# A change to a kernel

A Trainium2 kernel in Tile for eight cores. Each change is traced through the code before it is run; then its result is given, and at the end why.

## The inputs

From the reference program:

~~~python
D_MODEL = 2048
BATCH = 1
SEQ = 512
DEPTH = 1
SGU_WIDTH = D_MODEL // 2
SGU_CHUNK = 128
SGU_GROUPS = 8
SGU_GROUP_DIM = SGU_WIDTH // SGU_GROUPS
HY_WIDTH = D_MODEL // 2
HY_ORDER = 2
HY_SHORT = 3
HY_EMB = 33
HY_BANDS = (HY_EMB - 1) // 2
HY_FILTER_HIDDEN = 64
HY_DIRS = 2
HY_DECAY_TARGET = 1e-2
HY_FAST_DECAY = 0.3
HY_SLOW_DECAY = 1.5
HY_FILTER_INIT_SCALE = 0.05
N_BRANCHES = 2
D_FF = 4 * D_MODEL
IN_WIDTH = 2 * SGU_WIDTH + (HY_ORDER + 1) * HY_WIDTH + N_BRANCHES * D_MODEL
N_MOD = 6
DEEPNORM_ALPHA = (2.0 * DEPTH) ** 0.25
DEEPNORM_BETA = (8.0 * DEPTH) ** -0.25
LN_EPS = 1e-5
kernel_name = "hybrid_gmlp_hyena_deepnorm_adaln_block"
~~~

The reference program's inputs, by name, type and shape, before any split over the cores:

~~~text
x: bfloat16 [1, 512, 2048]
c: bfloat16 [1, 2048]
w_ada: bfloat16 [1, 2048, 12288]
b_ada: bfloat16 [1, 12288]
w_in: bfloat16 [1, 2048, 9216]
b_in: bfloat16 [1, 9216]
sgu_ln_g: bfloat16 [1, 1024]
sgu_ln_b: bfloat16 [1, 1024]
sgu_w: bfloat16 [1, 8, 128, 128]
sgu_b: bfloat16 [1, 8, 128]
hy_conv_w: bfloat16 [1, 3, 3072]
hy_conv_b: bfloat16 [1, 3072]
hy_w1: bfloat16 [1, 33, 64]
hy_b1: bfloat16 [1, 64]
hy_w2: bfloat16 [1, 64, 64]
hy_b2: bfloat16 [1, 64]
hy_freq: bfloat16 [1, 64]
hy_w3: bfloat16 [1, 64, 4096]
hy_skip: bfloat16 [1, 2, 1024]
w_branch_a: bfloat16 [1, 1024, 2048]
w_branch_b: bfloat16 [1, 1024, 2048]
w_o: bfloat16 [1, 2048, 2048]
b_o: bfloat16 [1, 2048]
ln1_g: bfloat16 [1, 2048]
ln1_b: bfloat16 [1, 2048]
w_m1: bfloat16 [1, 2048, 8192]
b_m1: bfloat16 [1, 8192]
w_m2: bfloat16 [1, 8192, 2048]
b_m2: bfloat16 [1, 2048]
ln2_g: bfloat16 [1, 2048]
ln2_b: bfloat16 [1, 2048]
~~~

## The kernel

This version passes the check below. Parts that the changes do not touch are left out, as marked.

~~~python
import math
from contextlib import contextmanager
import ml_dtypes
import numpy as np
import concourse.bass as bass
import concourse.tile as tile
from concourse import mybir
BF = mybir.dt.bfloat16
F32 = mybir.dt.float32
ACT = mybir.ActivationFunctionType
ALU = mybir.AluOpType
AX = mybir.AxisListType
GROUPS = [list(range(8))]
AXES = ("core_a", "core_b", "hbm")
L = 512
ALPHA = 2.0 ** 0.25
EPS = 1e-5
MAGIC = 1.5 * 2.0 ** 23
def input_shard_spec():
    return {
        "x": (None, AXES, None),
        "c": (None, AXES),
# ... lines 23 to 39 left out
def _split3(a):
    a = a.astype(np.float32)
    hi = a.astype(ml_dtypes.bfloat16)
    r = a - hi.astype(np.float32)
    mid = r.astype(ml_dtypes.bfloat16)
    lo = (r - mid.astype(np.float32)).astype(ml_dtypes.bfloat16)
    return hi, mid, lo
def _tiles(m):
    return np.ascontiguousarray(m.reshape(-1, 128, m.shape[1]).transpose(1, 0, 2))
def _constants():
    bf = ml_dtypes.bfloat16
# ... lines 51 to 73 left out
    eye = np.eye(128, dtype=np.float32)
    return dict(fdft=fdft, idft=idft, kdft=kdft, feats=np.ascontiguousarray(feats), win=win, eye=eye.astype(bf))
def kernel(tc, ins, outs):
    nc = tc.nc
    class Ordered:
        def __init__(self, eng, names):
            self.eng, self.names = eng, names
        def __getattr__(self, n):
            f = getattr(self.eng, n)
            if n not in self.names:
                return f
            return lambda *a, **k: tc.keep_in_program_order(f(*a, **k))
    v = Ordered(nc.vector, ("tensor_copy", "tensor_tensor", "tensor_scalar", "scalar_tensor_tensor", "tensor_reduce",
                            "reciprocal", "memset"))
    s = Ordered(nc.scalar, ("activation", "copy", "dma_start"))
    pool = Ordered(nc.gpsimd, ("tensor_scalar", "tensor_tensor"))
    pe = Ordered(nc.tensor, ("matmul", "transpose"))
    K = {n: nc.inline_tensor(a, name="const_" + n) for n, a in _constants().items()}
    I = {n: a for n, a in ins.items()}
    out = outs[0]
    dma = Ordered(nc.sync, ("dma_start",)).dma_start
    with tc.sbuf_pool(name="sb", bufs=1) as sb, tc.psum_pool(name="ps", bufs=1) as pp:
        def T(shape, dt=F32, name=None, tag=None):
            return sb.tile(list(shape), dt, name=name, tag=tag or name)
        def acc(name):
            return pp.tile([128, 512], F32, name=name, tag="acc", bufs=3)
        def ch(name):
            return pp.tile([128, 512], F32, name=name, tag="ch", bufs=3)
        turn = [0]
        def any_acc(name):
            turn[0] += 1
            return (acc, ch)[turn[0] % 2](name)
        def sm(name, shape=(128, 512), dt=F32):
            return pp.tile(list(shape), dt, name=name, tag="sm", bufs=2)
        def pinned(ins):
            seen = nc.cur_bb.bb.instructions
            at = next(i for i in range(len(seen) - 1, -1, -1) if seen[i] is ins)
            prev = next((i for i in reversed(seen[:at]) if i.engine == ins.engine), None)
            if prev is not None:
                tc.add_manual_dep(ins, prev.name, mybir.DependencyInfo(mybir.DependencyClass.NoSync, mybir.DependencyReason.DATA),
                                  reason="program order")
        @contextmanager
        def block(outs_, n, name):
            with tc.collective(replica_groups=GROUPS, shared_outs=outs_, sems=n, stream=name) as cc:
                for sig in cc.barrier_signals:
                    pinned(sig)
                yield cc
        def send(cc, i, dst, src, sync, pat, form="repeat"):
            inc = cc.remote_dma_broadcast_einops(dst, src, remote_sem=cc.sems[i], **{form: pat})
            pinned(cc.last_trigger.ins)
            cc.wait_inc(cc.sems[i], inc, acquire=[sync])
        def xchg(dst, src, pat, name):
            with block([dst], 1, name) as cc:
                send(cc, 0, dst, src, cc.shared_outs[0], pat)
# ... lines 128 to 132 left out
        def load_wada1(i):
            dma(out=wada1[:, :, i * 1024:(i + 1) * 1024], in_=wav[:, :, i * 1024:(i + 1) * 1024])
# ... lines 135 to 163 left out
        KS = [2 * r + j for j in range(2) for r in range(8)]
        def load_win(k):
            dma(out=win[:, k], in_=w5[k * 128:(k + 1) * 128, 2:5, bass.ds(pid * 128, 128)])
        def load_gate(g, a, z):
            dma(out=wgt[:, g, a:z, :], in_=w4[:, g, a:z, bass.ds(pid * 256, 256)])
        def load_uv(g, a, z):
            dma(out=wuv[:, g, a:z, :], in_=wz[:, g, a:z, bass.ds(pid * 128, 128)])
# ... lines 171 to 178 left out
        XP = ((0, 1024), (1024, 2048), (2048, 4096), (4096, 6144), (6144, 8192))
        xall = [xz[:, a:z].rearrange("p (r f) -> p r f", r=8) for a, z in XP]
        def xk(k):
            q, o = (k // 2, k % 2) if k < 4 else (1 + k // 4, k % 4)
            return xall[q].rearrange("p r (k t) -> p k r t", t=64)[:, o]
        def xf(k):
            return ct[:, k * 512:(k + 1) * 512]
        wo = ct[:, 8192:12288].rearrange("p (k c) -> p k c", c=256)
        gt = ct[:, 12288:14336].rearrange("p (n a c) -> p n a c", n=4, c=128)
# ... lines 188 to 197 left out
        def warm(n):
            p = acc("warm")
            for _ in range(n):
                pe.matmul(p[:].rearrange("p (n c) -> p n c", n=4), ones[:], ones[:].unsqueeze(1).to_broadcast([128, 4, 128]), start=True, stop=True)
        def transpose_x(j):
            for k in range(8):
                pe.transpose(pxt[j][:, k * 64:(k + 1) * 64], xt[:, (8 * j + k) * 128:(8 * j + k + 1) * 128], eye[0:64, 0:64])
# ... lines 205 to 210 left out
        pc = pp.tile([128, 2], BF, name="pc", tag="ch", bufs=3)
        pe.transpose(pc[:, 0:2], crow[:], eye[0:2, 0:2])
        csil = T([128, 2], BF, "csil")
        s.activation(csil[:], pc[:, 0:2], ACT.Silu)
        transpose_x(0)
        v.tensor_copy(xto[:, 0, :], pxt[0][:])
        mods = T([128, 96], F32, "mods")
        fb = T([64, 3], F32, "fb")
        h1 = T([64, 512], F32, "h1", tag="q4")
        hl = T([64, 2, 512], BF, "hl", tag="q3")
        def sin_layer(p_in, b, nm, mid=None):
            y = T([64, 512], F32, "sy" + nm, tag=f"q{b}")
            v.tensor_scalar(y[:], p_in, fb[:, 2:3], fb[:, b:b + 1], ALU.mult, ALU.add)
            if mid:
                mid()
            n = T([64, 512], F32, "sn" + nm, tag="q2")
            v.tensor_scalar(n[:], y[:], MAGIC, MAGIC, ALU.add, ALU.subtract)
            v.tensor_tensor(y[:], y[:], n[:], ALU.subtract)
            return y
        def first_layer():
            pr0 = pp.tile([128, 4], BF, name="pr0", tag="ch", bufs=3)
            pe.transpose(pr0[0:64, 0:3], rowsf[:], eye[0:3, 0:3])
            col0 = T([64, 3], F32, "col0")
            v.tensor_copy(col0[:], pr0[0:64, 0:3])
            v.tensor_scalar(fb[:, 2:3], col0[:, 2:3], 1.0 / (2 * math.pi), None, ALU.mult)
            v.tensor_scalar(fb[:, 0:2], col0[:, 0:2], fb[:, 2:3], None, ALU.mult)
            p1 = acc("p1")
            for i in range(3):
                pe.matmul(p1[0:64, :], w1[:], feats[:, i, :], start=(i == 0), stop=(i == 2))
            return p1
        def first_sin(p1, mid):
            y1 = sin_layer(p1[0:64, :], 0, "1", mid)
            y1s.append(y1)
        y1s = []
        def second_layer():
            p2 = acc("p2")
            for i in range(2):
                pe.matmul(p2[0:64, :], w2r[:], hl[:, i, :], start=(i == 0), stop=(i == 1))
            return p2
        def modpart(lo, hi, wsl, nm, p=None, mid=None):
            n = hi - lo
            pm = p or any_acc("pm" + nm)
            for q in range(n):
                if mid and q == n // 2:
                    mid()
                for j in range(2):
                    pe.matmul(pm[:, q:q + 1], wsl(j, q), csil[:, j:j + 1], start=(j == 0), stop=(j == 1))
            part = T([128, n], F32, "mpart" + nm)
            s.copy(part[:], pm[:, 0:n])
            return part
        def modsum(al, lo, hi):
            v.tensor_reduce(mods[:, lo:hi], al.rearrange("p r f -> p f r"), AX.X, ALU.add)
            v.tensor_tensor(mods[:, lo:hi], mods[:, lo:hi], badc[:, lo:hi], ALU.add)
        pb = sm("pb", (128, 96), BF)
        badc = T([128, 96], F32, "badc")
        def bias():
            pe.transpose(pb[:], badar[:], eye[0:96, 0:96])
            v.tensor_copy(badc[:], pb[:])
            v.tensor_scalar(badc[:, 16:32], badc[:, 16:32], 1.0, None, ALU.add)
        def mpiece(h, nm, p=None, mid=None):
            return modpart(0, 16, lambda j, q: wada1[:, j, (q // 8 * 16 + 8 * h + q % 8) * 128:(q // 8 * 16 + 8 * h + q % 8 + 1) * 128], nm, p=p, mid=mid)
        mv = mods[:, 0:32].rearrange("p (s h k) -> p h s k", s=2, h=2)
        bav = badc[:, 0:32].rearrange("p (s h k) -> p h s k", s=2, h=2)
        def modsum1(h, al):
            v.tensor_reduce(mv[:, h], al[:].rearrange("p r (s k) -> p s k r", s=2), AX.X, ALU.add)
            v.tensor_tensor(mv[:, h], mv[:, h], bav[:, h], ALU.add)
        def modulate(k):
            v.tensor_scalar(xf(k).rearrange("p (r t) -> p r t", r=8), xk(k), mods[:, 16 + k:17 + k], mods[:, k:k + 1], ALU.mult, ALU.add)
# ... lines 279 to 305 left out
        def more(n=1):
            for _ in range(n):
                if small:
                    small.pop(0)()
# ... lines 310 to 352 left out
        dma(out=wbb, in_=I["w_branch_b"][0].rearrange("(k p) c -> p k c", p=128))
        wada2 = rt[:].rearrange("p (b j c) -> p b j c", b=4, j=2)
        wm1 = rt[:].rearrange("p (b k c) -> p b k c", b=4, k=16)
        l2r = T([128, 3, 256], BF, "l2r")
        def load_ada(a, z):
            for i in range(a, z):
                dma(out=wada2[:, i], in_=wav[:, :, 4096 + i * 2048:6144 + i * 2048])
        w3p = T([64, 2, 2, 128], BF, "w3p", tag="a3")
        def w3_sums():
            v.tensor_tensor(w3p[:, 0], w3[:, 0:2], w3[:, 2:4], ALU.add)
            v.tensor_tensor(w3p[:, 1], w3[:, 0:2], w3[:, 2:4], ALU.subtract)
        def filt(n):
            p = (acc if n == 2 else sm)(f"pg{n}")
            pe.matmul(p[:], h2f[:, n * 128:(n + 1) * 128], w3p[:].rearrange("h a b c -> h (a b c)"), start=True, stop=True)
            v.tensor_tensor(gt[:, n], p[:].rearrange("p (a c) -> p a c", c=128),
                            wind[:, n, :].unsqueeze(1).to_broadcast([128, 4, 128]), ALU.mult)
            if n == 0:
                v.scalar_tensor_tensor(gt[0:1, 0, 0:2, :], skr[:], 1.0 / 512.0, gt[0:1, 0, 0:2, :], ALU.mult, ALU.add)
        pacc = {g: ch(f"pin{g}") for g in (2, 3, 4)}
        pg0 = [acc(f"pgt0{j}") for j in range(2)]
        def inproj(k):
            for g in (2, 3, 4):
                pe.matmul(pacc[g][:], win[:, k, g - 2, :], xf(k), start=(k == 0), stop=(k == 15))
            for j in range(2):
                pe.matmul(pg0[j][:], wgt[:, 0, k, j * 128:(j + 1) * 128], xf(k), start=(k == 0), stop=(k == 15))
        def spectrum(kt):
            ps = [sm(f"psp{kt}{a}") for a in range(2)]
            for a in range(2):
                for ri in range(2):
                    for n in range(2):
                        pe.matmul(ps[a][:, ri * 256:(ri + 1) * 256], kdft[:, ri, a, n, kt * 128:(kt + 1) * 128],
                                  gt[:, 2 * a + n, 2 * ri:2 * ri + 2, :].rearrange("p a c -> p (a c)"), start=(n == 0), stop=(n == 1))
            se = T([128, 512], F32, f"se{kt}", tag="q3")
            s.copy(se[:], ps[0][:])
            for a, op in ((0, ALU.add), (1, ALU.subtract)):
                v.tensor_tensor(spec[:, kt + 2 * a].rearrange("p a b c -> p (a b c)"), se[:], ps[1][:], op)
        mal = [T([128, 8, 16], F32, f"mal1{h}") for h in range(2)]
        xown = T([128, 8, 2, 64], BF, "xown", tag="st1")
        with block([mal[0][:], mal[1][:]] + xall, 7, "in") as cc:
            send(cc, 1, xall[0], xto[:, 0, 0:128], xall[0], "R p f -> S p R f")
            send(cc, 0, mal[0][:], mpa[:], mal[0][:], "R p f -> S p R f")
            send(cc, 6, xall[1], xto[:, 0, 128:256], xall[1], "R p f -> S p R f")
            send(cc, 4, xall[2], xto[:, 0, 256:512], xall[2], "R p f -> S p R f")
            def first_tiles():
                modsum1(0, mal[0])
                modulate(0)
                modulate(1)
            first_tiles()
            first_sin(p1, None)
            s.activation(h1[:], y1s[0][:], ACT.Sin, scale=6.283185)
            s.copy(hl[:, 0, :], h1[:])
            for k in range(2, 8):
                modulate(k)
            v.tensor_tensor(hl[:, 1, :], h1[:], hl[:, 0, :], ALU.subtract)
            inproj(0)
            inproj(1)
            transpose_x(1)
            s.copy(xto[:, 1, 0:256], pxt[1][:, 0:256])
            inproj(2)
            inproj(3)
            p2 = second_layer()
            mpb1 = mpiece(1, "b1", sm("pmb1"))
            y2 = sin_layer(p2[0:64, :], 1, "2")
            h2f = T([64, 512], BF, "h2f", tag="a4")
            s.activation(h2f[:], y2[:], ACT.Sin, scale=6.283185)
            send(cc, 2, mal[1][:], mpb1[:], mal[1][:], "R p f -> S p R f")
            send(cc, 3, xall[3], xto[:, 1, 0:256], xall[3], "R p f -> S p R f")
            s.copy(xto[:, 1, 256:512], pxt[1][:, 256:512])
            send(cc, 5, xall[4], xto[:, 1, 256:512], xall[4], "R p f -> S p R f")
            for k in range(4, 8):
                inproj(k)
            modsum1(1, mal[1])
            for k in range(8, 12):
                modulate(k)
            w3_sums()
            for k in range(12, 16):
                modulate(k)
        load_ada(0, 2)
        wsT = T([128, 128], BF, "wsT")
        rsr = T([1, 128], F32, "rsr", tag="vsq")
        lbr = T([1, 128], F32, "lbr")
        cola = T([128, 21], F32, "cola")
        rb = T([128, 128], F32, "rb")
        def sgu_rows(i):
            if i == 0:
                pwt = sm("pwt", (128, 128), BF)
                pe.transpose(pwt[:], sgw[:], eye[:])
                s.copy(wsT[:], pwt[:])
            elif i == 1:
                prs = sm("prs")
                pe.matmul(prs[0:1, 0:128], ones[:, 0:1], wsT[:], start=True, stop=True)
                s.copy(rsr[:], prs[0:1, 0:128])
                s.copy(lbr[:], lbrb[:])
            elif i == 2:
                prb = sm("prb")
                pe.matmul(prb[:, 0:128], lbr[:], rsr[:], start=True, stop=False)
                pe.matmul(prb[:, 0:128], ones[0:1, :], sbrb[:], start=False, stop=True)
                s.copy(rb[:], prb[:, 0:128])
            else:
                pra = sm("pra", (128, 21), BF)
                pe.transpose(pra[:], rowsa[:], eye[0:21, 0:21])
                s.copy(cola[:], pra[:])
        for i in range(8, 16):
            inproj(i)
            if i == 9:
                filt(0)
                sgu_rows(0)
            if i == 10:
                filt(1)
                sgu_rows(1)
            if i == 11:
                filt(2)
                filt(3)
            if i == 12:
                spectrum(0)
            if i == 13:
                sgu_rows(2)
                sgu_rows(3)
            if i == 14:
                spectrum(1)
        zc = T([128, 3, 512], BF, "zc", tag="SZ")
        zps = [T([128, 514], F32, f"zp{g}", tag=f"z{g}") for g in range(3)]
        c0s = [T([128, 512], F32, f"cv{g}", tag=("q0", "q1", "q4")[g]) for g in range(3)]
        for g in range(3):
            v.memset(zps[g][:, 0:1], 0.0)
            v.memset(zps[g][:, 513:514], 0.0)
        def conv_a(g):
            s.activation(zps[g][:, 1:513], pacc[2 + g][:], ACT.Identity, bias=cola[:, 2 + g:3 + g])
            s.activation(c0s[g][:], zps[g][:, 0:512], ACT.Identity, bias=cola[:, 18 + g:19 + g], scale=cola[:, 9 + g:10 + g])
        def conv_v(g):
            zp, c0 = zps[g], c0s[g]
            v.scalar_tensor_tensor(c0[:], zp[:, 1:513], cola[:, 12 + g:13 + g], c0[:], ALU.mult, ALU.add)
            v.scalar_tensor_tensor(zc[:, g, :], zp[:, 2:514], cola[:, 15 + g:16 + g], c0[:], ALU.mult, ALU.add)
        ut = T([128, 4, 128], BF, "ut0", tag="b0")
        x1t = T([128, 4, 128], BF, "x1t", tag="b1")
        def fold(src):
            eo = T([128, 2, 256], BF, f"eo{src}", tag=("b2", "b3")[src])
            v.tensor_tensor(eo[:, 0, :], zc[:, src, 0:256], zc[:, src, 511:255:-1], ALU.add)
            v.tensor_tensor(eo[:, 1, :], zc[:, src, 0:256], zc[:, src, 511:255:-1], ALU.subtract)
            return eo
        def tok_major(src, dst, eo):
            p = sm(f"pzt{src}", (128, 512), BF)
            for n in range(4):
                pe.transpose(p[:, n * 128:(n + 1) * 128], eo[:, n // 2, n % 2 * 128:n % 2 * 128 + 128], eye[:])
            v.tensor_copy(dst[:].rearrange("p n c -> p (n c)"), p[:])
        gates = [[T([128, 512], BF, f"gate{g}{j}") for j in range(2)] for g in range(2)]
        pv = []
        def open_gate(g, j, p):
            s.activation(gates[g][j][:], p[:], ACT.Sigmoid, bias=cola[:, 5 + 2 * g + j:6 + 2 * g + j])
        def gate_steps():
            pv.append(acc("pv"))
            pe.matmul(pv[0][:].rearrange("p (n c) -> p n c", n=4), ones[0:1, :], vbr[:].unsqueeze(1).to_broadcast([1, 4, 128]),
                      start=True, stop=False, skip_group_check=True)
            for k in range(16):
                for n in range(4):
                    pe.matmul(pv[0][:, n * 128:(n + 1) * 128], xf(k)[:, n * 128:(n + 1) * 128], wuv[:, 1, k, :],
                              start=False, stop=(k == 15 and n == 3), skip_group_check=True)
                yield
            p = acc("pu")
            for k in range(16):
                pe.matmul(p[:], wuv[:, 0, k, :], xf(k), start=(k == 0), stop=(k == 15))
                if k == 15:
                    s.activation(uT[:], p[:], ACT.Gelu, bias=cola[:, 0:1])
                yield
            for j in range(2):
                p = acc(f"pgt1{j}")
                for k in range(16):
                    pe.matmul(p[:], wgt[:, 1, k, j * 128:(j + 1) * 128], xf(k), start=(k == 0), stop=(k == 15))
                    if k == 15:
                        open_gate(1, j, p)
                    yield
        steps = gate_steps()
        def fill(n):
            for _ in range(n):
                next(steps, None)
        conv_a(0)
        conv_v(0)
        eo = fold(0)
        open_gate(0, 0, pg0[0])
        conv_a(1)
        conv_a(2)
        open_gate(0, 1, pg0[1])
        uT = T([128, 512], BF, "uT", tag="a0")
        fill(13)
        tok_major(0, ut, eo)
        conv_v(1)
        eo = fold(1)
        fill(3)
        vg = T([128, 4, 128], F32, "vg", tag="q5")
        vst = T([128, 8], F32, "vst")
        vsq = T([128, 128], F32, "vsq")
        for n in range(4):
            s.activation(vg[:, n, :], pv[0][:, n * 128:(n + 1) * 128], ACT.Gelu, accum_out=vst[:, n:n + 1])
        for n in range(4):
            s.activation(vsq[:], vg[:, n, :], ACT.Square, accum_out=vst[:, 4 + n:5 + n])
        s.copy(wada2[0:1, 2:4, 0, 0:1], vst[0:1, 0:2].unsqueeze(2))
        load_ada(2, 4)
        vsa = T([128, 8, 8], F32, "vsa")
        with block([vsa[:], xown[:], yall[0], yall[1]], 4, "y") as cc:
            send(cc, 0, vsa[:], vst[:], vsa[:], "R p f -> S p R f")
            send(cc, 3, xown[:].rearrange("p r j t -> p r (j t)"),
                 xto[:].rearrange("p h (s q) -> p (h s) q", s=4), xown[:].rearrange("p r j t -> p r (j t)"),
                 "R p S f -> S p R f", "rearrange")
            yfs = [T([128, 4, 128], BF, f"yf{i}", tag=("b3", "a1")[i]) for i in range(2)]
            def forward(o, u):
                pf = [ch(f"pf{o}{i}") for i in range(2)]
                for i in range(2):
                    for kt in range(4):
                        for n in range(2):
                            pe.matmul(pf[i][:, kt * 128:(kt + 1) * 128], fdft[:, i, n, kt * 128:(kt + 1) * 128], u[:, 2 * i + n, :],
                                      start=(n == 0), stop=(n == 1))
                return pf
            def product(o, pf):
                uc = pf[0][:].rearrange("p (k c) -> p k c", c=128)
                us = pf[1][:].rearrange("p (k c) -> p k c", c=128)
                kr = spec[:, :, 0, o, :]
                ki = spec[:, :, 1, o, :]
                tmp = [T([128, 4, 128], BF, f"ct{i}", tag=f"q{i}") for i in range(4)]
                v.tensor_tensor(tmp[0][:], uc, kr, ALU.mult)
                v.tensor_tensor(tmp[3][:], uc, ki, ALU.mult)
                v.tensor_tensor(tmp[1][:], us, ki, ALU.mult)
                v.tensor_tensor(yfs[0][:], tmp[0][:], tmp[1][:], ALU.subtract)
                v.tensor_tensor(tmp[2][:], us, kr, ALU.mult)
                v.tensor_tensor(yfs[1][:], tmp[2][:], tmp[3][:], ALU.add)
            t2 = [T([128, 512], F32, f"cvt{i}", tag=f"z{i}") for i in range(2)]
            for i in range(2):
                pool.tensor_scalar(t2[i][:], zps[2][:, 1 + i:513 + i], cola[:, 14 + 3 * i:15 + 3 * i], None, ALU.mult)
                pool.tensor_tensor(zc[:, 2, :] if i else c0s[2][:], c0s[2][:], t2[i][:], ALU.add)
            pf = forward(0, ut)
            fill(3)
            tok_major(1, x1t, eo)
            product(0, pf)
            fill(13)
            pi = ch("pi0")
            for i in range(2):
                for n in range(2):
                    for kt in range(4):
                        c = (2 * i + n) * 128
                        pe.matmul(pi[:, c:c + 128], idft[:, i, kt, n * 128:(n + 1) * 128], yfs[i][:, kt, :], start=(kt == 0), stop=(kt == 3))
            ut1 = T([128, 4, 128], BF, "ut1", tag="b2")
            um = [T([128, 2, 256], BF, f"um{i}", tag=f"q{i}") for i in range(2)]
            pih = pi[:].rearrange("p (i c) -> p i c", i=2)
            xh = x1t[:].rearrange("p (i n) c -> p i (n c)", i=2)
            for i in range(2):
                v.tensor_tensor(um[i][:], pih, xh if i == 0 else xh[:, ::-1, :], ALU.mult)
            for i in range(2):
                v.tensor_tensor(ut1[:, 2 * i:2 * i + 2, :].rearrange("p n c -> p (n c)"), um[i][:, 0, :], um[i][:, 1, :], ALU.add)
            prw = sm("prw", (128, 16), BF)
            pe.transpose(prw[:, 0:15], rowsb[:], eye[0:15, 0:15])
            colb = T([128, 15], F32, "colb")
            v.tensor_copy(colb[:], prw[:, 0:15])
            fill(7)
            vs = T([128, 8], F32, "vs")
            v.tensor_reduce(vs[:], vsa[:].rearrange("p r f -> p f r"), AX.X, ALU.add)
            v.tensor_scalar(vs[:], vs[:], 1.0 / 1024.0, None, ALU.mult)
            vm2 = T([128, 4], F32, "vm2")
            v.tensor_tensor(vm2[:], vs[:, 0:4], vs[:, 0:4], ALU.mult)
            v.tensor_tensor(vm2[:], vs[:, 4:8], vm2[:], ALU.subtract)
            vr = T([128, 4], F32, "vr")
            v.tensor_scalar(vm2[:], vm2[:], EPS, None, ALU.add)
            s.activation(vm2[:], vm2[:], ACT.Sqrt)
            v.reciprocal(vr[:], vm2[:])
            vn = T([128, 4, 128], BF, "vn", tag="a2")
            for n in range(4):
                v.tensor_scalar(vn[:, n, :], vg[:, n, :], vs[:, n:n + 1], vr[:, n:n + 1], ALU.subtract, ALU.mult)
            pf = forward(1, ut1)
            product(1, pf)
            fill(9)
            pmx = sm("pmx")
            for n in range(4):
                pe.matmul(pmx[:, n * 128:(n + 1) * 128], vn[:, n, :], wsT[:], start=True, stop=True)
            mx = T([128, 4, 128], F32, "mx", tag="q4")
            v.scalar_tensor_tensor(mx[:], pmx[:].rearrange("p (n q) -> p n q", q=128), colb[:, 0:1],
                                   rb[:].unsqueeze(1).to_broadcast([128, 4, 128]), ALU.mult, ALU.add)
            ya = T([128, 512], BF, "ya", tag="a3")
            v.tensor_tensor(ya[:], mx[:].rearrange("p n q -> p (n q)"), uT[:], ALU.mult)
            send(cc, 1, yall[0], ya[:], yall[0], "R p f -> S p R f")
            fill(10)
            pi = ch("pi1")
            for i in range(2):
                for kt in range(4):
                    pe.matmul(pi[:, i * 256:(i + 1) * 256], yfs[i][:, kt, :], idft[:, i, kt, :], start=(kt == 0), stop=(kt == 3))
            yb = T([128, 512], BF, "yb", tag="b4")
            di = T([128, 256], F32, "di", tag="q2")
            s.copy(di[:], pi[:, 256:512])
            sd = T([128, 2, 256], F32, "sd", tag="q3")
            v.tensor_tensor(sd[:, 0, :], pi[:, 0:256], di[:], ALU.add)
            v.tensor_tensor(sd[:, 1, :], pi[:, 0:256], di[:], ALU.subtract)
            v.tensor_tensor(yb[:, 0:256], sd[:, 0, :], zc[:, 2, 0:256], ALU.mult)
            v.tensor_tensor(yb[:, 511:255:-1], sd[:, 1, :], zc[:, 2, 511:255:-1], ALU.mult)
            send(cc, 2, yall[1], yb[:], yall[1], "R p f -> S p R f")
            v.tensor_copy(wo[0:1, 0, 0:1], yb[0:1, 0:1])
            dma(out=wo, in_=I["w_o"][0].rearrange("(k p) c -> p k c", p=128))
        fill(1)
        p = any_acc("pmb")
        for q in range(48):
            if q % 6 == 0:
                fill(1)
            for j in range(2):
                pe.matmul(p[:, q:q + 1], wada2[:, q // 16, j, q % 16 * 128:(q % 16 + 1) * 128], csil[:, j:j + 1], start=(j == 0), stop=(j == 1))
        fill(64)
        mpb = T([128, 48], F32, "mpb")
        s.copy(mpb[:], p[:, 0:48])
        malb = T([128, 8, 48], F32, "malb", tag="mal")
        mixall = ct[:, 0:8192].rearrange("p (h r j f) -> p h r j f", h=2, r=8, j=2)
        qall = T([128, 2, 8, 2, 258], BF, "qall", tag="RD")
        stall = T([8, 2, 2, 512], BF, "stall", tag="SZ")
        malg = T([128, 8, 16], F32, "malg")
        ta = T([128, 2, 512], F32, "ta", tag="RJ")
        m1v = I["w_m1"][0].rearrange("(k p) c -> p k c", p=128)
        m2v = I["w_m2"][0].rearrange("(r f p) c -> p f r c", r=8, f=8)
        wm2 = et[:].rearrange("p (f r c) -> p f r c", f=8, r=8)
        def load_wm1(c):
            for q in range(2):
                dma(out=wm1[:, c, 8 * q:8 * q + 8, :], in_=m1v[:, 8 * q:8 * q + 8, c * 256:(c + 1) * 256])
        def bra(h):
            hs = slice(h * 256, (h + 1) * 256)
            for j in range(2):
                p = acc(f"pa{h}{j}")
                for k in range(8):
                    pe.matmul(p[:, 0:256], wba[:, k, j * 128:(j + 1) * 128], yall[0][:, k, hs], start=(k == 0), stop=(k == 7))
                v.tensor_tensor(ta[:, j, hs], p[:, 0:256], gates[0][j][:, hs], ALU.mult)
        lng = T([128, 32], F32, "lng")
        own = T([128, 4, 2], F32, "own")
        gall = T([128, 16], F32, "gall")
        ball = T([128, 16], F32, "ball")
        gown = T([128, 2], F32, "gown")
        gbo = T([128, 2], F32, "gbo")
        with block([mixall, qall[:], stall[:], malg[:], malb[:]], 12, "mid") as cc:
            send(cc, 11, malb[:], mpb[:], malb[:], "R p f -> S p R f")
            plr = sm("plr", (128, 32), BF)
            pe.transpose(plr[:], lrow[:], eye[0:32, 0:32])
            v.tensor_copy(lng[:], plr[:])
            bra(0)
            for h in range(2):
                hs = slice(h * 256, (h + 1) * 256)
                for j in range(2):
                    mix = T([128, 256], BF, f"mix{h}{j}", tag=f"b{2 * h + j}")
                    p = ch(f"pbh{h}{j}")
                    for k in range(8):
                        pe.matmul(p[:, 0:256], wbb[:, k, j * 128:(j + 1) * 128], yall[1][:, k, hs], start=(k == 0), stop=(k == 7))
                    tb = T([128, 256], F32, f"tb{j}", tag=("a2", "a4")[j])
                    v.tensor_tensor(tb[:], p[:, 0:256], gates[1][j][:, hs], ALU.mult)
                    v.tensor_tensor(mix[:], tb[:], ta[:, j, hs], ALU.add)
                    send(cc, 2 * h + j, mixall[:, h, :, j, :], mix[:], mixall[:, h, :, j, :], "R p f -> S p R f")
                if h:
                    v.tensor_copy(wm1[0:1, 0, 0:16:8, 0:1], mix[0:1, 0:2].unsqueeze(2))
                    load_wm1(0)
                if h == 0:
                    bra(1)
            modsum(malb[:], 32, 80)
            for i in range(3):
                v.tensor_copy(own[:, i, :], mods[:, bass.ds(pidv * 2 + (32 + 16 * i), 2)])
            v.tensor_tensor(gbo[:], own[:, 0, :], colb[:, 1:3], ALU.mult)
            xb = [T([128, 512], F32, f"xb{j}", tag=f"q{2 + j}") for j in range(2)]
            for j in range(2):
                v.tensor_scalar(xb[j][:].rearrange("p (r t) -> p r t", t=64), xown[:, :, j, :], ALPHA, gbo[:, j:j + 1], ALU.mult, ALU.add)
            v.scalar_tensor_tensor(gown[:], own[:, 2, :], 1.0, colb[:, 3:5], ALU.add, ALU.mult)
            v.scalar_tensor_tensor(gall[:], mods[:, 64:80], 1.0, lng[:, 0:16], ALU.add, ALU.mult)
            v.scalar_tensor_tensor(ball[:], mods[:, 64:80], 1.0, lng[:, 16:32], ALU.add, ALU.mult)
            v.tensor_tensor(ball[:], ball[:], mods[:, 48:64], ALU.add)
            qf = qall[:, 0].rearrange("p r j f -> p (r j) f")
            v.tensor_copy(qf[:, :, 256], gall[:])
            v.tensor_copy(qf[:, :, 257], ball[:])
            r1 = T([128, 2, 512], F32, "r1", tag="RJ")
            rbf = T([128, 2, 512], BF, "rbf", tag="q4")
            rsq = T([128, 2, 512], BF, "rsq", tag="q5")
            def project(h, j):
                hs = slice(h * 256, (h + 1) * 256)
                q = T([128, 256], BF, f"qs{h}{j}", tag=("b4", "a3", "b2", "b3")[2 * h + j])
                p = any_acc(f"po{h}{j}")
                for i, k in enumerate(KS):
                    pe.matmul(p[:, 0:256], wo[:, k, j * 128:(j + 1) * 128], mixall[:, h, k // 2, k % 2, :], start=(i == 0), stop=(i == 15))
                v.scalar_tensor_tensor(r1[:, j, hs], p[:, 0:256], own[:, 0, j:j + 1], xb[j][:, hs], ALU.mult, ALU.add)
                s.activation(q[:], r1[:, j, hs], ACT.Copy, scale=gown[:, j:j + 1])
                v.tensor_copy(rbf[:, j, hs], r1[:, j, hs])
                s.activation(rsq[:, j, hs], r1[:, j, hs], ACT.Square)
                send(cc, 4 + 2 * h + j, qall[:, h, :, j, 0:256], q[:], qall[:, h, :, j, :], "R p f -> S p R f")
                if h == 0 and j == 1:
                    v.tensor_copy(wm1[0:1, 1, 0:16:8, 0:1], q[0:1, 0:2].unsqueeze(2))
                    load_wm1(1)
            def sums(h):
                hs = slice(h * 256, (h + 1) * 256)
                pst = sm(f"pst{h}")
                for i, t in ((0, rbf), (1, rsq)):
                    for j in range(2):
                        pe.matmul(pst[0:1, i * 256:(i + 1) * 256], ones[:, 0:1], t[:, j, hs], start=(j == 0), stop=(j == 1))
                st = T([1, 2, 512], BF, f"st{h}", tag=("z1", "st1")[h])
                v.tensor_copy(st[:, 0, :], pst[0:1, :])
                v.tensor_tensor(st[:, 1, :], pst[0:1, :], st[:, 0, :], ALU.subtract)
                send(cc, 8 + h, stall[:, h], st[:], stall[:, h], "R p a f -> S (R p) a f")
                if h == 0:
                    v.tensor_copy(wm1[0:1, 2, 0:16:8, 0:1], st[0:1, 0, 0:2].unsqueeze(2))
                    load_wm1(2)
            project(0, 0)
            project(0, 1)
            project(1, 0)
            sums(0)
            project(1, 1)
            mpg = modpart(80, 96, lambda j, q: wada2[:, 3, j, q * 128:(q + 1) * 128], "g")
            load_wm1(3)
            for j, n in enumerate(("ln2_g", "ln2_b", "b_m2")):
                dma(out=l2r[:, j, :], in_=I[n][:, :].to_broadcast([128, 256]))
            abr = T([128, 256], BF, "abr", tag="z1")
            dma(out=abr[:], in_=I["ln1_b"][:, bass.ds(pid * 256, 256)].to_broadcast([128, 256]))
            send(cc, 10, malg[:], mpg[:], malg[:], "R p f -> S p R f")
            def up(h, f):
                n = 258 if h == 0 else 256
                p = any_acc(f"pm1{h}{f}")
                for i, k in enumerate(KS):
                    pe.matmul(p[:, 0:n], wm1[:, f // 2, k, f % 2 * 128:f % 2 * 128 + 128], qall[:, h, k // 2, k % 2, 0:n],
                              start=(i == 0), stop=(i == 15))
                return p
            pm = {(0, 0): up(0, 0)}
            sums(1)
        mub = T([128, 512], F32, "mub", tag="z0")
        std = T([128, 512], F32, "std", tag="z2")
        var = T([128, 512], F32, "var", tag="q0")
        gb = T([128, 8, 2], F32, "gb")
        rst2 = T([128, 4], F32, "rst2")
        rst = T([128, 4], F32, "rst")
        fall0 = T([128, 8, 8, 256], BF, "fall0", tag="RB")
        fall = [fall0[:], ct[:].rearrange("p (f r c) -> p f r c", f=8, r=8)]
        ftb = T([128, 4, 256], BF, "ftb", tag="q1")
        def stats(h):
            hs = slice(h * 256, (h + 1) * 256)
            ps = sm(f"pstb{h}")
            for i in range(2):
                pe.matmul(ps[:], ones[0:8, :], stall[:, h, i, :], start=(i == 0), stop=(i == 1))
            v.tensor_scalar(mub[:, hs], ps[:, 0:256], 1.0 / 2048.0, None, ALU.mult)
            v.tensor_tensor(var[:, hs], mub[:, hs], mub[:, hs], ALU.mult)
            v.scalar_tensor_tensor(var[:, hs], ps[:, 256:512], 1.0 / 2048.0, var[:, hs], ALU.mult, ALU.subtract)
            v.tensor_scalar(var[:, hs], var[:, hs], EPS, None, ALU.add)
            s.activation(std[:, hs], var[:, hs], ACT.Sqrt)
        def tok_scale(h):
            hs = slice(h * 256, (h + 1) * 256)
            pr2 = sm(f"pr2{h}")
            for n in range(2):
                for q in range(2):
                    c = q * 256 + n * 128
                    for i in range(2):
                        pe.matmul(pr2[:, 2 * q + n:2 * q + n + 1], stall[:, h, i, c:c + 128], ones[0:8, 0:1], start=(i == 0), stop=(i == 1))
            ms = T([128, 2, 2], F32, f"ms{h}")
            m2 = T([128, 2], F32, f"mm{h}")
            v.tensor_scalar(ms[:].rearrange("p q n -> p (q n)"), pr2[:, 0:4], 1.0 / 2048.0, None, ALU.mult)
            v.tensor_tensor(m2[:], ms[:, 0, :], ms[:, 0, :], ALU.mult)
            v.scalar_tensor_tensor(m2[:], ms[:, 1, :], EPS, m2[:], ALU.add, ALU.subtract)
            s.activation(m2[:], m2[:], ACT.Sqrt)
            v.reciprocal(rst[:, 2 * h:2 * h + 2], m2[:])
            v.tensor_tensor(rst2[:, 2 * h:2 * h + 2], rst[:, 2 * h:2 * h + 2], rst[:, 2 * h:2 * h + 2], ALU.mult)
        dg = T([128, 2, 128], F32, "dg", tag="q3")
        dgh = T([128, 2, 2, 128], BF, "dgh", tag="a0")
        g2b = T([128, 256], F32, "g2b", tag="gate00")
        gbm2 = T([128, 256], F32, "gbm2", tag="gate01")
        x1 = T([128, 2, 512], BF, "x1", tag="q2")
        lg = T([128, 2], F32, "lg")
        def g2_diag():
            v.tensor_scalar(lg[:], colb[:, 3:5], ALPHA, None, ALU.mult)
            for j in range(2):
                v.tensor_scalar(dg[:, j, :], eye[:], own[:, 3, j:j + 1], None, ALU.mult)
            v.tensor_copy(dgh[:, 0], dg[:])
            v.tensor_tensor(dgh[:, 1], dg[:], dgh[:, 0], ALU.subtract)
        def g2_rows():
            pg2 = sm("pg2")
            for i in range(2):
                pe.matmul(pg2[:, 0:256], ones[:], dgh[:, i].rearrange("p j c -> p (j c)"), start=(i == 0), stop=(i == 1))
            v.tensor_copy(g2b[:], pg2[:, 0:256])
            v.tensor_tensor(gbm2[:], g2b[:], l2r[:, 2, :], ALU.mult)
            v.scalar_tensor_tensor(gbm2[:], abr[:], ALPHA, gbm2[:], ALU.mult, ALU.add)
        def residual(h, j):
            hs = slice(h * 256, (h + 1) * 256)
            v.tensor_tensor(r1[:, j, hs], r1[:, j, hs], mub[:, hs], ALU.subtract)
            v.tensor_scalar(x1[:, j, hs], r1[:, j, hs], lg[:, j:j + 1], None, ALU.mult)
        sall = [T([128, 8, 4 if n == 3 else 2], F32, f"sall{n}") for n in range(4)]
        with block(fall + [sall[0][:]], 17, "ffn") as cc:
            for h in range(2):
                hs = slice(h * 256, (h + 1) * 256)
                for f in range(8):
                    p = pm[h, f] if (h, f) in pm else up(h, f)
                    if f == 0:
                        pm[h, 1] = up(h, 1)
                        pm[h, 2] = up(h, 2)
                        stats(h)
                    if h == 0:
                        v.tensor_scalar(gb[:, f, 0:1], p[:, 256:257], -1.0, None, ALU.mult)
                        v.tensor_tensor(gb[:, f, 1:2], p[:, 257:258], colb[:, 7 + f:8 + f], ALU.add)
                    a = T([128, 256], F32, f"fa{f % 2}", tag=("a2", "a4")[f % 2])
                    v.scalar_tensor_tensor(a[:], mub[:, hs], gb[:, f, 0:1], p[:, 0:256], ALU.mult, ALU.add)
                    v.scalar_tensor_tensor(a[:], std[:, hs], gb[:, f, 1:2], a[:], ALU.mult, ALU.add)
                    ft = T([128, 256], BF, f"ft{f}", tag=("b4", "a3", "b0", "b1")[f])[:] if f < 4 else ftb[:, f - 4, :]
                    if h == 0:
                        v.tensor_copy(wm2[0:1, f, 0, 0:1], a[0:1, 0:1])
                        dma(out=wm2[:, f], in_=m2v[:, f])
                    s.activation(a[:], a[:], ACT.Relu)
                    s.activation(ft, a[:], ACT.Square)
                    send(cc, 8 * h + f, fall[h][:, f], ft, fall[h][:, f], "R p f -> S p R f")
                    if f == 3 and h == 0:
                        modsum(malg[:], 80, 96)
                        v.tensor_copy(own[:, 3, :], mods[:, bass.ds(pidv * 2 + 80, 2)])
                    if f == 4 and h == 0:
                        g2_diag()
                    if f == 7:
                        tok_scale(h)
# ... lines 856 to 861 left out
            def down(n):
                p = any_acc(f"pm2{n}")
                fo = fall[n // 2][:, :, :, (n % 2) * 128:(n % 2) * 128 + 128]
                r2 = T([128, 256], F32, f"r2_{n % 2}", tag=("gate10", "a0")[n % 2])
# ... lines 866 to 869 left out
                for q in range(parts):
                    cs = slice(q * w, (q + 1) * w)
                    if q:
                        p = any_acc(f"pm2{n}h")
                    for f in range(8):
                        for r in range(8):
# ... lines 876 to 885 left out
                    else:
                        s.activation(r2s[:, cs], r2[:, cs], ACT.Square, scale=2048.0 ** -0.5, accum_out=s2[:, 1, q:q + 1])
                return r2, s2[:].rearrange("p a b -> p (a b)")
            def norm(n, r2):
                m2 = T([128, 2], F32, f"m2_{n % 2}")
# ... lines 891 to 902 left out
                v.scalar_tensor_tensor(yo[:], r2[:], rs2[:], l2r[:, 1, :], ALU.mult, ALU.add)
                return yo
            r2, s2 = down(0)
            send(cc, 16, sall[0][:], s2, sall[0][:], "R p f -> S p R f")
# ... lines 907 to 920 left out
~~~

## The check

Each version is built for the chip and then run in the instruction-level simulator with its race detector on. The run must end, and the outputs must be finite and agree with the reference within bounds. A version can fail by a data race, a semaphore race, a deadlock, NaN or inf, wrong values, a read of memory that it has not written, or a refusal by the build. The simulator fills memory that was never written with NaN and refuses most reads of bytes that still belong to an earlier tile. Tile gives a tile its slot at its first write; tiles of one tag take their slots in the order in which the code first writes them, while other ready work may be reordered; a deadlock over slots is found when the kernel is built. The race detector takes semaphore waits and drains, with what follows from them, as order. Queue order serves between TensorE's matmuls and transposes, except in the row-tile case below; on another engine it does not order a compute instruction's write after an earlier compute instruction's read, whatever the distance. It also counts as data races, when nothing orders them, two engines on one PSUM bank and 32-partition quadrant, reads included; two matmuls from different row tiles of one tiling mode into one bank and quadrant; and two Pool instructions in which different Q7 cores both read or both write the same 16 partitions, the cores being counted from each operand's start partition. A wait on an engine's compute instruction covers its earlier compute instructions. Most reads of SBUF or PSUM bytes last written under another tensor's name are refused, padding included.

## Change 1, to the kernel above

~~~diff
--- before.py
+++ after.py
@@ -562,6 +562,11 @@
                             pe.matmul(pf[i][:, kt * 128:(kt + 1) * 128], fdft[:, i, n, kt * 128:(kt + 1) * 128], u[:, 2 * i + n, :],
                                       start=(n == 0), stop=(n == 1))
                 return pf
+            def spill(pf):
+                us = [T([128, 512], BF, f"us{i}", tag=("b0", "b1")[i]) for i in range(2)]
+                for i in range(2):
+                    s.copy(us[i][:], pf[i][:])
+                return us
             def product(o, pf):
                 uc = pf[0][:].rearrange("p (k c) -> p k c", c=128)
                 us = pf[1][:].rearrange("p (k c) -> p k c", c=128)
@@ -602,6 +607,7 @@
             colb = T([128, 15], F32, "colb")
             v.tensor_copy(colb[:], prw[:, 0:15])
             fill(7)
+            pf = spill(forward(1, ut1))
             vs = T([128, 8], F32, "vs")
             v.tensor_reduce(vs[:], vsa[:].rearrange("p r f -> p f r"), AX.X, ALU.add)
             v.tensor_scalar(vs[:], vs[:], 1.0 / 1024.0, None, ALU.mult)
@@ -615,9 +621,17 @@
             vn = T([128, 4, 128], BF, "vn", tag="a2")
             for n in range(4):
                 v.tensor_scalar(vn[:, n, :], vg[:, n, :], vs[:, n:n + 1], vr[:, n:n + 1], ALU.subtract, ALU.mult)
-            pf = forward(1, ut1)
+            pmb = acc("pmb")
+            mq = list(range(48))
+            def mod_fill():
+                fill(1)
+                for q in mq[:2]:
+                    for j in range(2):
+                        pe.matmul(pmb[:, q:q + 1], wada2[:, q // 16, j, q % 16 * 128:(q % 16 + 1) * 128], csil[:, j:j + 1], start=(j == 0), stop=(j == 1))
+                del mq[:2]
             product(1, pf)
-            fill(9)
+            for _ in range(9):
+                mod_fill()
             pmx = sm("pmx")
             for n in range(4):
                 pe.matmul(pmx[:, n * 128:(n + 1) * 128], vn[:, n, :], wsT[:], start=True, stop=True)
@@ -627,7 +641,8 @@
             ya = T([128, 512], BF, "ya", tag="a3")
             v.tensor_tensor(ya[:], mx[:].rearrange("p n q -> p (n q)"), uT[:], ALU.mult)
             send(cc, 1, yall[0], ya[:], yall[0], "R p f -> S p R f")
-            fill(10)
+            for _ in range(5):
+                mod_fill()
             pi = ch("pi1")
             for i in range(2):
                 for kt in range(4):
@@ -643,16 +658,11 @@
             send(cc, 2, yall[1], yb[:], yall[1], "R p f -> S p R f")
             v.tensor_copy(wo[0:1, 0, 0:1], yb[0:1, 0:1])
             dma(out=wo, in_=I["w_o"][0].rearrange("(k p) c -> p k c", p=128))
-        fill(1)
-        p = any_acc("pmb")
-        for q in range(48):
-            if q % 6 == 0:
-                fill(1)
-            for j in range(2):
-                pe.matmul(p[:, q:q + 1], wada2[:, q // 16, j, q % 16 * 128:(q % 16 + 1) * 128], csil[:, j:j + 1], start=(j == 0), stop=(j == 1))
-        fill(64)
+            while mq:
+                mod_fill()
+            fill(64)
         mpb = T([128, 48], F32, "mpb")
-        s.copy(mpb[:], p[:, 0:48])
+        s.copy(mpb[:], pmb[:, 0:48])
         malb = T([128, 8, 48], F32, "malb", tag="mal")
         mixall = ct[:, 0:8192].rearrange("p (h r j f) -> p h r j f", h=2, r=8, j=2)
         qall = T([128, 2, 8, 2, 258], BF, "qall", tag="RD")
~~~

### Trace

1. The hunks in the diff's order.
- Hunk 1 adds `spill`, which makes two bf16 SBUF tiles `us0`, `us1` under tags `b0`, `b1` and copies two PSUM `ch` tiles into them on ScalarE.
- Hunk 2 calls `spill(forward(1, ut1))` after `fill(7)`, before the `vs` statistics.
- Hunk 3 removes the later `forward(1, ut1)`, opens `pmb = acc("pmb")`, and replaces `fill(9)` with nine `mod_fill()` trips over `mq`.
- Hunk 4 replaces `fill(10)` with five `mod_fill()` trips.
- Hunk 5 moves the remaining modulation columns and `fill(64)` inside the "y" block, drops `any_acc("pmb")` (one step of `turn`), and lets `mpb` read `pmb`.

2. Hunk 1, tags. Tag `b0` holds `ut` (4 x 128 bf16 = 1024 bytes), then `us0` (512 bf16 = 1024 bytes), then `mix00`, then `ft2`. Tag `b1` holds `x1t`, `us1`, `mix01`, `ft3`. Is `ut` or `x1t` read after `us` takes its slot? `ut` is read only by `forward(0, ut)`. `x1t` is read only through `xh` in the two `um` multiplications, and both stand before `ut1`, on which `forward(1, ut1)` depends. So no reader of the old tiles follows, and the slots do not grow.

3. Hunk 1, next tenants. `mix00` is first written in the "mid" block. The readers of `us0` and `us1` are the four multiplications at the head of `product(1, pf)`, on VectorE, long before. Tile places the releases and the semaphores. No circle closes, since `mix00` waits only for work that never waits for "mid".

4. Hunk 1, operands. `s.copy(us[i][:], pf[i][:])` reads fp32 PSUM and writes bf16 SBUF, which ScalarE may do; the Trainium skill restricts narrow writes only when the destination is PSUM. In `product`, `pf[0][:].rearrange("p (k c) -> p k c", c=128)` gives [128, 4, 128] from a [128, 512] tile, equal to `kr` and `ki`. Both inputs of the multiplications are now in SBUF; `us0`, `us1` and `spec` as used here span 128 partitions and start at partition 0, so the different-quadrant hazard that the VectorE page describes does not arise. All 512 columns of each `us` are written: `forward` fills four `kt` ranges of 128 in each `pf`, and the copy takes the whole.

5. Hunk 1, values. The spectrum of the second convolution is rounded to bf16 before the product. The products themselves go to `tmp`, already bf16, and `yfs` is bf16 too. The extra relative error is of the order 2^-9, the same size as a rounding already present next to it. That is unlikely to leave a bound that admits the present roundings, although the bound is not printed.

6. Hunk 2, order. On TensorE, `fill(7)` was followed by `forward(1, ut1)` with no TensorE work between, so the TensorE order is the same. On ScalarE the two copies now precede the `Sqrt` on `vm2`. Can ScalarE block on something that needs that `Sqrt`? The copies wait for `forward(1)`, which waits for `ut1`, which waits for `um` and `pi0`. None uses `vr` or `vn`; `vn` comes later and feeds only `pmx`. No cycle.

7. Hunk 2, slots of `ch` (three). First writes run `pf00`, `pf01`, `pi0`, `pf10`, `pf11`, `pi1`. `pf10` and `pf11` need the slots of `pf00` and `pf01`, released by `product(0)`; `pi1` can take that of `pi0`, released by the `um` reads, and `pf10`, `pf11` are now released early by ScalarE. The order of the tag is unchanged.

8. Hunk 3, counts of the generator. It yields 16 (`pv`) + 16 (`pu`) + 32 (`pgt1`) = 64 times. Before the block: 13 + 3 = 16. Inside: 3 + 13 = 16, finishing `pu` at step 32 with its Gelu into `uT`; then `fill(7)` gives 39. Nine trips reach 48, so the ninth finishes `pgt10` and issues `open_gate(1, 0, p)`. Five trips reach 53. `mq` has 48 - 28 = 20 columns left, ten trips, reaching 63. `fill(64)` issues step 64 with `open_gate(1, 1, p)` and then exhausts harmlessly. Both gates are therefore complete before "mid" reads them.

9. Hunk 3, slots of `acc` (three). First writes: `pv`, `pu`, `pgt10`, `pmb`, `pgt11`, `pa00`, and so on. In trip 1, `fill(1)` writes step 40 of the open `pgt10`, then `pmb` needs a slot: `pv` was released after the Gelu into `vg`, `pu` after the Gelu into `uT`. In trip 10, `pgt11` opens; live are `pmb` and perhaps `pgt10`, so the third slot, that of `pu` or `pv`, serves. Can `pmb`, held long, starve `bra(0)`? `pa00` takes the slot of `pgt10` and `pa01` that of `pgt11`, and `pmb` ends with `s.copy(mpb[:], pmb[:, 0:48])` before "mid". Three slots suffice at each point.

10. Hunk 3, accumulation. Each column `q` is `start` at j=0 and `stop` at j=1, back to back; `fill(1)` runs before the pair, in another bank. The Trainium skill says a `first_mm` clears the bits of the whole bank and leaves data, and every earlier column is already complete. Trip 1 writes columns 0, 1; trip 12 columns 22, 23; the last, trip 24, columns 46, 47. All 48 are written before the copy. The groups of `pgt1` are live beside `pmb` in other tiles, hence other banks, and that of `pv` is complete and released before `pmb` starts.

11. Hunk 3, weights. Columns 0 to 31 read `wada2[:, 0:2]`, loaded by `load_ada(0, 2)` before the `inproj` loop's second half. Columns 32 to 47 start at trip 17 and read `wada2[:, 2]`, loaded by `load_ada(2, 4)` before the "y" block, behind `s.copy(wada2[0:1, 2:4, 0, 0:1], ...)`. The reads moved earlier but stay behind these writes in code order, so Tile makes TensorE wait. The DMA depends on `vst`. The overwriter of the same `rt` bytes, `load_wm1(0)`, stays in "mid", after all readers.

12. Hunk 4. `send(cc, 1, ...)` keeps its place, and its source `ya` needs `pmx`, issued after nine trips whose columns reach only q=17, within the first load. So the send does not wait for the late weight load. `pi1` follows 14 trips, q at most 27.

13. Hunk 5, the block. The moved work stays after the `wo` DMA in code, as `fill` did before. `xf(k)` reads `ct[:, 0:8192]` and `wo` writes 8192 to 12287, disjoint. `mixall` reuses `ct[:, 0:8192]` in "mid", whose opening still follows every `xf` read. Nothing in the moved lines waits for a semaphore of "mid", and no `cc.sems` index or count changed.

14. Hunk 5, `turn`. Dropping one `any_acc` swaps the parity of every later call: `po`, `pmg`, `pm1`, `pm2`. At `ffn` f=0 three are live (`pm100`, `pm101`, `pm102`), two in one tag and one in the other under either parity, within three slots each. `project` tiles are consumed in turn by VectorE. `down` is partly left out; its printed part takes one `any_acc` per part, and acc and ch are alike in shape and count.

15. Names. The removed kernel-level `p` has no later unassigned reader: the loops in "mid" and "ffn" assign their own. `mq` is mutated by `del mq[:2]`, which needs no rebinding, and `mq[:2]` is a copy.

16. Weighing. No fault was found. The riskiest access is the early reuse of `b0` and `b1` by `us`; `ut1` depending on the `um` reads of `x1t` closes it. Second is `pmb` held in `acc` across `pgt11`, closed by the released `pu` and `pv`. A small doubt remains on the added bf16 rounding. The forecast is that the version passes.

Verdict before the run: it passes the check (chance of passing: 88 in 100).

### Result

The version passed the check.

## Why change 1 passed

A near version deadlocked:

~~~text
concourse.bass_interp.DeadlockException: Deadlock detected!
Tile ct0_807 (needed by I-811, InstTensorTensor from kernel.py::85) is waiting for a slot of tag 'q0' of pool 'sb' (bufs=1); all of that tag's slots are held by us0_787.
If the tiles on a line above must be live at the same time, raise bufs= for their tag or give some of them another tag.
Core 0, ins I-812, InstTensorTensor from kernel.py::85 deadlocked waiting for instruction I-811, InstTensorTensor from kernel.py::85 to start in instruction I-812
Core 0, ins I-813, InstTensorTensor from kernel.py::85 deadlocked waiting for instruction I-812, InstTensorTensor from kernel.py::85 to start in instruction I-813
[cut]
~~~

From that version to this one:

~~~diff
--- before.py
+++ after.py
@@ -564,5 +564,5 @@
                 return pf
             def spill(pf):
-                us = [T([128, 512], BF, f"us{i}", tag=("q0", "q4")[i]) for i in range(2)]
+                us = [T([128, 512], BF, f"us{i}", tag=("b0", "b1")[i]) for i in range(2)]
                 for i in range(2):
                     s.copy(us[i][:], pf[i][:])
~~~

The near version broke on the tag of the spilled tiles. `product(1, pf)` reads `us0` as `uc` and allocates its own scratch with `tag=f"q{i}"` for i in 0 to 3. Its first instruction, `v.tensor_tensor(tmp[0][:], uc, kr, ALU.mult)`, first writes `ct0` and reads `us0`. `v.tensor_tensor(tmp[3][:], uc, ki, ALU.mult)` then reads `us0` again.

In the near version `us0` sat in `q0`, which has one slot. `ct0` therefore needed the slot of a tile that this same instruction still had to read. The message says so: `ct0_807`, needed by I-811, waits for `q0`, held by `us0_787`, and I-812 waits for I-811. The message gives only the wrapper line in `Ordered` for each instruction, but the tile name settles I-811: a tile takes its slot at its first write, and the first write of `ct0` after `us0` exists is the `tmp[0]` multiplication of `product(1, pf)`. I-812 carries the next number and waits behind it. The other near tag, `q4`, is not among `product`'s tags; its next tenant is `mx`, after the product.

`tag=("b0", "b1")[i]` prevents this. `product` writes only `q0` to `q3`, `b3` and `a1`. The earlier tenants `ut` and `x1t` have had their last reads before the copies, because `forward(1, ut1)` needs `ut1`. The next tenants, `mix00` and `mix01`, come in "mid".

The deciding rule, one slot per tag held until the last access, comes from `bufs=1` and the message. The pass covers the simulator only.

On a chip. No chip run of this version is shown, and a pass in the simulator leaves that open.

The trace in hindsight. The forecast was right. Steps 2 and 3 decided it, by listing the tenants of `b0` and `b1`; neither compared them in words with `product`'s own `q` tags.

Step 3 is false in "the four multiplications at the head of `product(1, pf)`": three stand before the `yfs[0]` subtraction, the fourth, `tmp[2]`, after it. Step 11 is false in "The overwriter of the same `rt` bytes, `load_wm1(0)`": blocks 1 and 2 are rewritten by `load_wm1(1)` and `load_wm1(2)`, all in "mid" after columns 0 to 47 are read.

Step 9 guessed which slots `pa00` and `pa01` take. Step 14 partly rested on the left-out part of `down`. The result settles, for this check, the bf16 rounding of step 5 and the three `acc` slots of step 9.

To carry over. When a tile is spilled into a single-slot tag, compare that tag with every tile first written by the instructions that read the spill; an output in the same tag waits for its own input's release.
